# A change to a kernel

A Trainium2 kernel in raw Bass. Each change is traced through the code before it is run; then its result is given, and at the end why.

## The inputs

From the reference program:

~~~python
D_MODEL = 1024
BATCH = 1
SEQ = 256
DEPTH = 2
GDN_HEADS = D_MODEL // 256
GDN_DK = 128
GDN_DV = 128
GDN_CONV = 4
GDN_CHUNK = 64
MOBA_HEADS = D_MODEL // 128
MOBA_DH = 64
MOBA_BLOCK = 256
MOBA_TOPK = 3
MOBA_QCHUNK = 32
ROPE_DIMS = MOBA_DH // 4
ROPE_THETA = 500000.0
GDN_QK_W = GDN_HEADS * GDN_DK
GDN_V_W = GDN_HEADS * GDN_DV
MOBA_W = MOBA_HEADS * MOBA_DH
D_MIX = GDN_V_W + MOBA_W
IN_SPLITS = (GDN_QK_W, GDN_QK_W, GDN_V_W, GDN_HEADS, GDN_HEADS, GDN_V_W, MOBA_W, MOBA_W, MOBA_W)
N_IN = sum(IN_SPLITS)
D_FF = 256 * ((8 * D_MODEL // 3 + 255) // 256)
FFN_CONV = 3
DEEPNORM_ALPHA = (2 * DEPTH) ** 0.25
DEEPNORM_BETA = (8 * DEPTH) ** -0.25
LN_EPS = 1e-5
NORM_EPS = 1e-6
DEPTH_2 = 1
HEAD_DIM = 64
N_DIFF_HEADS = D_MODEL // 2 // (2 * HEAD_DIM)
DIFF_WIDTH = N_DIFF_HEADS * 2 * HEAD_DIM
N_DIL_HEADS = D_MODEL // 2 // HEAD_DIM
DIL_WIDTH = N_DIL_HEADS * HEAD_DIM
MIX_WIDTH = DIFF_WIDTH + DIL_WIDTH
DIL_PATTERNS = ((128, 1), (512, 4), (2048, 16))
def setup_inputs(seed=0):
    out = dict(first_inputs(seed))
    for name, value in second_inputs(seed + 1).items():
        if name != "x":
            out[name + "_2"] = value
    return out
def setup_inputs(seed=0):
    import zlib
    import numpy as np
    out = dict(_drawn_inputs(seed))
    spreads = {}
    factors = {'gdn_norm_g': 5.669,
     'ffn_conv_b': 5.227,
     'norm1_g_2': 2.776,
     'lam_q2_2': 5.885,
     'lam_k2_2': 4.862,
     'subln_g_2': 4.244,
     'norm2_g_2': 3.745,
     'norm_f_g_2': 2.871}
    for name, (base, spread) in spreads.items():
        noise = np.random.default_rng([zlib.crc32(name.encode()), seed]).standard_normal(out[name].shape)
        drawn = base * np.exp(spread * noise) if base else spread * noise
        out[name] = __import__('jax').numpy.asarray(drawn.astype(out[name].dtype))
    for name, factor in factors.items():
        out[name] = (out[name] * factor).astype(out[name].dtype)
    return out
~~~

## The kernel

This version passes the check below. Parts that the changes do not touch are left out, as marked.

~~~python
import numpy as np
from contextlib import ExitStack
import concourse.bass as bass
from concourse import mybir
F32 = mybir.dt.float32
U32 = mybir.dt.uint32
ACT = mybir.ActivationFunctionType
ALU = mybir.AluOpType
AX = mybir.AxisListType
P = 128
S = 256
T = S // P
D = 1024
KT = D // P
# ... lines 15 to 17 left out
CHUNK = 64
FF = 2816
# ... lines 20 to 22 left out
NE, CAP = 16, 32
BUCKETS, BIAS_HEADS = 32, 12
# ... lines 25 to 28 left out
RING = 4
# ... lines 30 to 42 left out
KP = FT // 2
PAIR_AT = [(u, kk, n) for u, n in enumerate(DOWN_PAIRS) for kk in range(n)]
# ... lines 45 to 47 left out
LAST_ORDER = (1, 6, 2, 5, 3, 7, 4)
UNITS_IN_2 = [0, 512, 1024, 1536, 2048, 2560]
GU_RING = 4
# ... lines 51 to 57 stand in the diff
FIRST_PAIR_BANKS = (6, 7)
BLOCK_BANKS = (3, 2)
UP_RING = 3
POOL_PAIRS = 2
UP_PLACE = {1: (0, 0), 2: (0, 1), 6: (0, 2), 5: (0, 3), 3: (1, 0), 7: (1, 1), 4: (1, 2)}
# ... lines 63 to 70 stand in the diff
H2_BANKS = (0, 1, 4, 5)
HID_BANKS, OUT_BANK = (3, 4, 6), (4, 0)
def constants():
    i = np.arange(P)[:, None]
    j = np.arange(P)[None, :]
    same = (i // CHUNK) == (j // CHUNK)
    neg = lambda ok: np.where(ok, 0.0, NEG)
    token, b = i % CHUNK, np.arange(CHUNK)[None, :]
    parts = {
# ... lines 80 to 108 left out
    at, cols = {}, 0
    for name, a in parts.items():
        at[name] = (cols, a.shape[1])
        cols += a.shape[1]
    return np.ascontiguousarray(np.concatenate([np.asarray(a, np.float32) for a in parts.values()], 1)), at
def bias_tables():
    rel = np.arange(-(S - 1), S + 1)
    n = np.abs(rel)
    half, exact = BUCKETS // 2, BUCKETS // 4
# ... lines 118 to 141 left out
def build(nc, a, out, scratch, CAT):
    ctx = ExitStack()
    with ctx:
        free = SBUF_FLOATS
        arena = ctx.enter_context(nc.sbuf_tensor("arena", [P, free], F32))
        banks = ctx.enter_context(nc.psum_tensor("bank", [P, 8 * 512], F32))
        ps = [banks[:, 512 * i:512 * i + 512] for i in range(8)]
        sems = {}
        def sem(name):
            if name not in sems:
                sems[name] = ctx.enter_context(nc.semaphore(name))
            return sems[name]
# ... lines 154 to 158 left out
            def take(self, *dims):
                n = int(np.prod(dims))
                assert self.at + n <= self.hi, (dims, self.at, n, self.hi)
                v = arena[:, self.at:self.at + n]
                self.at += n
                if len(dims) == 2:
                    v = v.rearrange("p (x y) -> p x y", y=dims[1])
                if len(dims) == 3:
                    v = v.rearrange("p (x y z) -> p x y z", y=dims[1], z=dims[2])
                if len(dims) == 4:
                    v = v.rearrange("p (x y z w) -> p x y z w", y=dims[1], z=dims[2], w=dims[3])
                return v
# ... lines 171 to 174 left out
        ident, ones = table("ident"), table("ones")
# ... lines 176 to 178 left out
        mixT = keep.take(KT, S)
# ... lines 180 to 183 left out
        neg_max, exp_sum, inv_sum = keep.take(4, 2), keep.take(4, 2), keep.take(4, 2)
        ring_at = keep.at
        ring = keep.take(RING, SLOT)
# ... lines 187 to 194 stand in the diff
            return v if n is None else v.rearrange("p (k n) -> p k n", n=n)
        layer_scratch = Region(after_ring, free)
        ln_g, ln_b = layer_scratch.take(D), layer_scratch.take(D)
# ... lines 198 to 242 left out
        def down_blocks(i):
            u, kk, n = PAIR_AT[i]
            wt = slot(U_DOWN + u, 1024)
            weights = wt[:, kk, 0:512], wt[:, kk, 512:], wt[:, n + kk, 0:512], wt[:, n + kk, 512:]
            rows = hidT[:, i, 0:P], hidT[:, i, P:S], hidT[:, KP + i, 0:P], hidT[:, KP + i, P:S]
            return (weights, rows) + tuple([y[:, k, :] for k in range(3)] for y in (hidden_sums[i % SUM_RING], weight_sums[i % SUM_RING]))
        second_scratch = Region(after_experts_ring, free)
        gain = second_scratch.take(D)
        c_tiny = second_scratch.take(320)
        bias_dil = Region(second_scratch.at, free).take(2 * H, 3 * P)
        normed_rows = second_scratch.take(T, D)
        out_quarters = second_scratch.take(D // 4)
        after_quarters = second_scratch.take(2 * H * 3 * P - T * D - D // 4)
        gate_up_extra = second_scratch.take(2, FF)
# ... lines 257 to 268 left out
        expert_gate = mix_flat[:, 0:HALF]
        ahead_gate = expert_gate, const[:, CAT["cum"][0]:CAT["cum"][0] + HALF]
        expert_x = xT.rearrange("p x y -> p (x y)")[:, 0:KT * CAP].rearrange("p (k s) -> p k s", s=CAP)
        placing = xT.rearrange("p x y -> p (x y)")[:, 256:512]
        hidden_t = xT.rearrange("p x y -> p (x y)")[:, 512:512 + (HT + 1) * 64].rearrange("p (k s) -> p k s", s=64)
        hidden_flat = xT.rearrange("p x y -> p (x y)")[:, 512:1024]
        ahead_up = {(0, 0): hidden_flat, (0, 1): after_extra, (2, 0): after_quarters[:, 0:384], (2, 1): after_quarters[:, 384:768]}
# ... lines 276 to 281 stand in the diff
            v = c_tiny[:, second_tiny_at[0]:second_tiny_at[0] + n]
            second_tiny_at[0] += n
            assert second_tiny_at[0] <= 320
            return v if len(dims) == 1 else v.rearrange("p (x y) -> p x y", y=dims[1])
        router_w = second_tiny(KT, NE)
        router_gain = second_tiny(KT)
        sum_sq, inv_rms = second_tiny(T), second_tiny(T)
# ... lines 289 to 292 left out
        router, rmax, rsum = second_tiny(T, NE + 1), second_tiny(T), second_tiny(T)
        slots, chosen_pair, places = second_tiny(T, NE + 1), second_tiny(T, 2), second_tiny(2)
# ... lines 295 to 300 left out
        def _(sp):
            sp.sem_inc(sem("rows_used"), ROW_UNITS)
# ... lines 303 to 314 left out
            def stream(l, u, halves, before=None):
                name, value = before or (used(l, u - RING) if u >= RING else used(l - 1, UNITS + u - RING))
                sp.wait_ge(sem(name), value)
                for to_, from_ in halves:
                    sp.dma_start(to_, from_).then_inc(sem(f"slot_in{u % RING}"), 16)
# ... lines 320 to 323 left out
            def rows(w, l, k0, n, u):
# ... lines 325 to 330 left out
            for l in range(DEPTH):
                name, value = used(l - 1, UNITS - RING)
                sp.wait_ge(sem(name), value)
                def first_blocks(lo, hi):
                    return sp.dma_start(slot(0)[:, lo * D:hi * D], a["first_in"][l, :, lo * D:hi * D])
                if l == 0:
                    first_blocks(0, 1).then_inc(sem("first_columns"), 16)
                    sp.dma_start(xT[:, 4:8, :], a["x_t"][:, 4:8, :]).then_inc(sem("xT_in1"), 16)
# ... lines 339 to 342 left out
                for u in (2, 1) + tuple(range(3, len(UNITS_IN))):
                    name = UNITS_IN[u]
                    stream(l, u, columns(a["w_in"], l, OFF[name], AB_COLUMNS if name == "ab" else 512, u))
                    if u == RING - 1:
                        if l:
                            sp.wait_ge(sem("x_rows"), at(l, "x_rows", 2))
                        sp.dma_start(conv_w, a["conv_columns"][l]).then_inc(sem("conv_in"), 16)
                        for i in range(2):
                            for to_, name_ in ((dt_bias, "gdn_dt_bias"), (a_log, "gdn_a_log")):
                                sp.dma_start(to_[CHUNK * i:CHUNK * i + CHUNK, :], a[name_][bass.ds(l, 1), i, :].broadcast_to([CHUNK, PAIRS])).then_inc(sem("small_in"), 16)
                        sp.dma_start(norm_gain, a["gdn_norm_g"][bass.ds(l, 1), :].rearrange("o p -> p o")).then_inc(sem("small_in"), 16)
                        sp.dma_start(ln_g, bcast(a["ln1_g"], l, D)).then_inc(sem("ln1_in"), 16)
                        sp.dma_start(ln_b, bcast(a["ln1_b"], l, D)).then_inc(sem("ln1_in"), 16)
                        if l == 0:
                            for t in range(T):
                                sp.dma_start(x[:, t, :], a["x"][0, t * P:(t + 1) * P, :]).then_inc(sem("x_in"), 16)
                for i in range(2):
                    stream(l, U_OUT + i, rows(a["w_out"], l, 4 * i, 4, U_OUT + i))
                for i in range(11):
# ... lines 362 to 366 left out
                    if i == RING - 1:
                        sp.wait_ge(sem("x_rows"), at(l, "x_rows", 4))
                        sp.dma_start(ln_g, bcast(a["ln2_g"], l, D)).then_inc(sem("ln2_in"), 16)
                        sp.dma_start(ln_b, bcast(a["ln2_b"], l, D)).then_inc(sem("ln2_in"), 16)
                k0 = 0
                for i, n in enumerate(DOWN_PAIRS):
                    s = slot(U_DOWN + i, 1024)
                    low, high = (a["w_down"][bass.ds(l, 1), k * P:(k + n) * P, :].rearrange("o (k p) n -> p (o k) n", p=P) for k in (k0, KP + k0))
                    stream(l, U_DOWN + i, [(s[:, 0:n], low), (s[:, n:2 * n], high)])
                    k0 += n
            for u, c in enumerate(UNITS_IN_2):
                stream(DEPTH, u, columns(a["w_in_2"], 0, c, 512, u), ("projected_2", 2 * (u - RING + 1)) if u >= RING else None)
# ... lines 379 to 405 stand in the diff
            gate_ahead(1)
            up_ahead(0, 1)
# ... lines 408 to 418 stand in the diff
            sp.wait_ge(sem("logits"), T)
            up_ahead(0, 0)
            def stream_gate_up(e, ks, ahead=0):
                for k in ks:
                    sp.wait_ge(sem("gate_up_free"), e * KT + (ahead * KT + k + 1))
                    gate_up(e, k, (k + GU_RING - 1) % GU_RING, ahead)
            def stream_down(e, ks, ahead=0):
                for k in ks:
                    sp.wait_ge(sem("down_free"), e * DOWNS + (ahead * DOWNS + k + 1))
                    down(e, k, ahead)
            for k in range(GU_RING + 1, KT):
                sp.wait_ge(sem("gate_up_free"), k)
                if k > EXTRA + 1:
# ... lines 432 to 445 stand in the diff
            with sp.Fori(1, NE - 2) as e:
                stream_gate_up(e, range(1, KT), 1)
                stream_down(e, range(D_RING), 1)
# ... lines 449 to 455 stand in the diff
                    sp.wait_ge(sem("final_rows"), 2 * t + h + 1)
                    sp.dma_start(out[0, t * P:(t + 1) * P, cs], x[:, t, cs]).then_inc(sem("stored"), 16)
            sp.wait_ge(sem("stored"), 32 * T)
        @block.gpsimd
        def _(pool):
            pool.dma_start(bucket_table[0:BUCKETS + 1, :], a["bias_table"]).then_inc(sem("bias_in"), 16)
            pool.dma_start(bucket_bias[0:BUCKETS, :], a["rel_bias_2"]).then_inc(sem("bias_in"), 16)
# ... lines 463 to 465 left out
            def up_sums(l, j):
                u = U_UP + j // 2
                r, first = u % RING, 16 if u % RING == 0 else 0
                pool.wait_ge(sem(f"slot_in{r}"), l * (UNITS // RING * 32 - first) + 32 * (u // RING + 1) - first)
# ... lines 470 to 481 left out
            def down_sums(l, i):
                u = U_DOWN + PAIR_AT[i][0]
                r, first = u % RING, 16 if u % RING == 0 else 0
                pool.wait_ge(sem(f"slot_in{r}"), l * (UNITS // RING * 32 - first) + 32 * (u // RING + 1) - first)
# ... lines 486 to 516 left out
            pool.dma_start(gain, a["norm1_g_2"].broadcast_to([P, D])).then_inc(sem("gain_in"), 16)
# ... lines 518 to 522 left out
            pool.dma_start(subln_gain, a["subln_g_2"].broadcast_to([P, P])).then_inc(sem("second_small_in"), 16)
            for n, name in enumerate(("lam_q1_2", "lam_k1_2", "lam_q2_2", "lam_k2_2")):
                pool.dma_start(lambda_vectors[:, n, :], a[name].broadcast_to([P, DH])).then_inc(sem("second_small_in"), 16)
            pool.dma_start(router_w, a["w_router_2"][0].rearrange("(k p) e -> p k e", p=P)).then_inc(sem("second_small_in"), 16)
# ... lines 527 to 532 left out
            pool.dma_start(gain, a["norm2_g_2"].broadcast_to([P, D])).then_inc(sem("gain_in"), 16)
            pool.wait_ge(sem("h2_rows"), T)
            pool.dma_start(gain, a["norm_f_g_2"].broadcast_to([P, D])).then_inc(sem("gain_in"), 16)
# ... lines 536 to 550 left out
        def out_read(l, pairs, pi):
            kind = pairs[pi][0]
            done = sum(1 for k_, _ in pairs[:pi + 1] if k_ == kind)
            return (sem("diff_read"), done) if kind == "diff" else (sem("attended_read"), at(l, "attended_read", done))
        @block.tensor
        def _(pe):
# ... lines 557 to 573 left out
            def channels(u, j0, bank, t=None, step=1, half=None):
                w = slot(u, 512)
                lo, n = (0, S) if t is None else (t * P, P)
# ... lines 577 to 581 left out
            def tokens(u, t, bank, half=None):
                w = slot(u, 512)
                for k in range(KT) if half is None else range(KT // 2 * half, KT // 2 * (half + 1)):
                    last = mm(ps[bank][:, :], xT[:, k, t * P:(t + 1) * P], w[:, k, :], start=(k == 0), stop=(k == KT - 1))
                return last
# ... lines 587 to 647 left out
            def attention(l, pairs, at_step={}, after_step={}):
                n = 2 * len(pairs)
                for i in range(n + 4):
                    if i < n:
                        kind, pr = pairs[i // 2]
                        q, k, _, E, PT = attention_operands(kind)
                        banks, before = score_banks(kind, i), i - (2 if kind == "causal" else 1)
# ... lines 655 to 663 left out
                    if 2 <= i < n + 2:
                        b = i - 2
                        kind, pr = pairs[b // 2]
                        E = attention_operands(kind)[3]
# ... lines 668 to 675 left out
                    if i >= 5 and i % 2 == 1:
                        pi = (i - 5) // 2
                        kind, pr = pairs[pi]
                        _, _, v, _, PT = attention_operands(kind)
# ... lines 680 to 698 left out
            def first_channels(j0, bank, t=None):
                w = slot(0).rearrange("p (j k n) -> p j k n", k=KT, n=P)
                lo, n = (0, S) if t is None else (t * P, P)
# ... lines 702 to 726 left out
            for l in range(DEPTH):
# ... lines 728 to 809 left out
                def blocks(t):
# ... lines 811 to 911 left out
                def mix_half(n):
                    m, half = n // 2, n % 2
# ... lines 914 to 1039 left out
            def diff_mix_half(q):
                m, half = q // 2, q % 2
# ... lines 1042 to 1096 left out
            for t in range(T):
                pe.wait_ge(sem("affinities"), t + 1)
                tr(ps[6 + t][0:NE, t * P:(t + 1) * P], router[:, t, 0:NE], ident).then_inc(sem("affinities_transposed"), 1)
            keep_clock(4)
            def token_columns(tokens, ready, bank, done):
# ... lines 1102 to 1104 left out
                last.then_inc(sem(done), 1)
# ... lines 1106 to 1109 left out
            def rows_gathered(done):
                for t in range(T):
                    pe.wait_ge(sem("one_hot"), T * done - T + t + 1)
# ... lines 1113 to 1115 left out
                pe.wait_ge(sem("pair_ready"), done)
# ... lines 1117 to 1119 left out
            def gathered_transposed(done):
                pe.wait_ge(sem("gathered_copied"), done)
                for h in range(2):
                    last = tr(ps[7][:, 256 + h * P:256 + (h + 1) * P], gathered[:, h * P:(h + 1) * P], ident)
                last.then_inc(sem("gathered_transposed"), 1)
            pe.wait_ge(sem("h2_rows"), T)
            rows_gathered(1)
# ... lines 1127 to 1148 stand in the diff
                        for q in range(4):
                            c = (q % 2) * HALF + c0
                            w = weights[:, q // 2, c:c + n]
                            if first and k == EXTRA + 1 and q < 2:
                                w = ahead_gate[q][:, c0:c0 + n]
                            elif first and k == EXTRA + 1 and b != 1:
                                w = ahead_up[b, q % 2]
                            last = mm(ps[b][32 * q:32 * q + 32, 0:n], expert_x[:, k, :], w, start=(k == 0), stop=(k == KT - 1))
                    last.then_inc(sem("gate_up_free"), 1)
                for b, (c0, n) in enumerate(PIECES):
                    pe.wait_ge(sem("expert_hidden"), e * 3 + b + 1)
# ... lines 1160 to 1192 stand in the diff
            def copy_x1T(l, n):
                act.wait_ge(sem("x1_transposed"), at(l, "x1_transposed", 2 * n + 2))
                f(xT[:, 4:8, P:2 * P], ps[7][:, :].rearrange("p (x y) -> p x y", y=P), ACT.Copy).then_inc(sem("x1_copied"), 1)
            def attention(l, pairs, at_step={}, first_in_step={}):
                n = 2 * len(pairs)
                for i in range(n + 5):
                    if i in first_in_step:
                        first_in_step[i]()
                    if i < n:
                        E = attention_operands(pairs[i // 2][0])[3]
# ... lines 1203 to 1209 left out
                    if 2 <= i < n + 2:
                        b = i - 2
                        kind, pr = pairs[b // 2]
                        PT = attention_operands(kind)[4]
# ... lines 1214 to 1228 left out
            for l in range(DEPTH):
# ... lines 1230 to 1238 left out
                def silu(i):
                    act.wait_ge(sem("convolved"), at(l, "convolved", i + 1))
                    v = qkv[:, CONV_CHANNELS[i]:CONV_CHANNELS[i] + 2, :]
                    if i in (2, 3):
                        to_ = v
                    else:
                        by_block = (key_blocks if i < 2 else value_blocks).rearrange("p (c g) i b -> p g i c b", g=PAIRS)
                        to_, v = by_block[:, i % 2], v.rearrange("p i (c b) -> p i c b", b=CHUNK)
                    f(to_, v, ACT.Silu).then_inc(sem("channels_silu"), 1)
                def read(i, dst, func=ACT.Copy):
                    act.wait_ge(sem("projected"), at(l, "projected", i + 1))
                    f(dst, ps[DENSE[i][2]][:, :], func).then_inc(sem("projection_read"), 1)
                def pair_of(y, i):
                    return y[:, 2 * (i % 2):2 * (i % 2) + 2, :].rearrange("p x y -> p (x y)")
                def scaled_rows(dst, scale, bank, half, done):
# ... lines 1254 to 1256 left out
                    last.then_inc(sem(done), 1)
# ... lines 1258 to 1287 left out
                f(q_squares, qkv[:, 0:4, :], ACT.Square).then_inc(sem("squares"), 1)
# ... lines 1289 to 1304 left out
                for half in range(2):
                    act.wait_ge(sem("kv_rows"), at(l, "kv_rows", 3 + half))
# ... lines 1307 to 1366 left out
                if l == DEPTH - 1:
                    act.wait_ge(sem("x_rows"), at(l, "x_rows", 5))
                    f(mix_flat[:, 0:D], x[:, 0, :], ACT.Square, accum_out=sum_sq[:, 0:1])
                    act.drain()
                    f(inv_rms[:, 0:1], sum_sq[:, 0:1], ACT.Sqrt, scale=1.0 / D, bias=norm_eps).then_inc(sem("first_rms_root"), 1)
                layer_norm_root(1, 1)
            L = DEPTH
            def rms(n, t):
                if n == 0:
                    act.wait_ge(sem("x_rows"), at(L, "x_rows", t + 1))
# ... lines 1377 to 1384 stand in the diff
                act.drain()
                f(inv_rms[:, t:t + 1], sum_sq[:, t:t + 1], ACT.Sqrt, scale=1.0 / D, bias=norm_eps).then_inc(sem("rms_root"), 1 if n else 2)
            rms(0, 1)
            copy_x1T(L, 0)
            def copy_projected(n):
                u, i = n // 2, n % 2
                dst = (qaT, kaT, va, qdT, kdT, vd)[u]
# ... lines 1392 to 1409 left out
            attention(L, SECOND_PAIRS, {i: lambda n=n: copy_projected(n) for i, n in SECOND_READS.items()}
                      | {i: lambda pi=pi: diff_squares(pi) for pi, i in enumerate((8, 9, 11))} | {13: diff_roots, 16: lambda: diff_mixed(1)},
                      {15: lambda: diff_mixed(0)})
            def copy_gathered(done):
                act.wait_ge(sem("rows_gathered"), done)
                f(gathered, ps[7][:, 0:256], ACT.Copy).then_inc(sem("gathered_copied"), 1)
            for t in range(T):
                rms(1, t)
            for t in range(T):
# ... lines 1419 to 1425 stand in the diff
                for b, (c0, n) in enumerate(PIECES):
# ... lines 1427 to 1435 stand in the diff
        @block.vector
        def _(v):
            w = nc.vector
            def attention(l, pairs, at_step={}):
                n = 2 * len(pairs)
                for i in range(n + 5):
# ... lines 1442 to 1458 left out
                    if 1 <= i <= n:
                        b = i - 1
                        kind, pr = pairs[b // 2]
                        E = attention_operands(kind)[3]
# ... lines 1463 to 1465 left out
                        if kind == "diff":
# ... lines 1467 to 1470 left out
                            w.scalar_tensor_tensor(E[:, b % 4, 0, :], E[:, b % 4, 0, :], inv_sum[:, b % 4, 0:1], E[:, b % 4, 1, :], ALU.mult, ALU.add).then_inc(sem("probs"), 1)
# ... lines 1472 to 1566 left out
            for l in range(DEPTH):
# ... lines 1568 to 1637 left out
                def half(y, t):
# ... lines 1639 to 1717 left out
                w.scalar_tensor_tensor(out_arg, out_sq, 1.0 / DK, query_eps, ALU.mult, ALU.add).then_inc(sem("output_args"), 1)
# ... lines 1719 to 1725 left out
                def partial(m):
                    v.wait_ge(sem("mix_partial"), at(l, "mix_partial", m + 1))
                    xs = x[:, m // 2, (m % 2) * 512:(m % 2 + 1) * 512]
                    w.scalar_tensor_tensor(xs, xs, ALPHA, ps[m % 2][:, :], ALU.mult, ALU.add).then_inc(sem("partial_added"), 1)
# ... lines 1730 to 1736 left out
                def down_sums(i):
                    u, kk, n = PAIR_AT[i]
                    if kk == 0:
                        r, k = (U_DOWN + u) % RING, (U_DOWN + u) // RING
                        first = 16 if r == 0 else 0
                        v.wait_ge(sem(f"slot_in{r}"), l * (UNITS // RING * 32 - first) + 32 * (k + 1) - first)
# ... lines 1743 to 1768 left out
                def up_summed(j):
                    pair = FIRST_PAIR_BANKS if j == AHEAD else PAIR_BANKS[j % 2]
                    v.wait_ge(sem("up_product"), at(l, "up_product", j + 1))
                    to_ = ps[BLOCK_BANKS[j % 2]].rearrange("p (x y) -> p x y", y=P)
                    first, even, odd_, third = (up_blocks[:, n:n + 1, :] for n in range(4))
# ... lines 1774 to 1782 left out
                    w.tensor_tensor(to_[:, 2:3, :], third, block(pair, 4), ALU.subtract).then_inc(sem("up_summed"), 1)
# ... lines 1784 to 1809 left out
            def rms(n, t, dst, done):
                if n and t == 0:
                    v.wait_ge(sem("gain_in"), 16 * (n + 1))
# ... lines 1813 to 1822 stand in the diff
            v.wait_ge(sem("second_small_in"), 112)
            w.tensor_mul(router_w, router_w, router_gain.unsqueeze(2).broadcast_to([P, KT, NE]))
            w.memset(slots[:, :, NE:NE + 1], 0.0)
            w.memset(router[:, :, NE:NE + 1], 0.0)
            w.tensor_copy(chosen_pair[:, :, 0], table("tok_col"))
            for n in range(2):
                w.tensor_mul(lambda_vectors[:, 2 * n, :], lambda_vectors[:, 2 * n, :], lambda_vectors[:, 2 * n + 1, :])
            w.tensor_scalar(subln_gain, subln_gain, 1.0 - LAMBDA_INIT, None, ALU.mult)
# ... lines 1831 to 1871 left out
            def router_bias(t):
# ... lines 1873 to 1875 left out
                w.tensor_mul(rmax[:, t:t + 1], rmax[:, t:t + 1], inv_rms[:, t:t + 1]).then_inc(sem("router_bias"), 1)
            def affinities(t):
# ... lines 1878 to 1880 left out
                w.tensor_scalar(router[:, t, 0:NE], router[:, t, 0:NE], rsum[:, t:t + 1], None, ALU.mult).then_inc(sem("affinities"), 1)
# ... lines 1882 to 1907 left out
            def one_hot_rows(e):
                for t in range(T):
                    w.tensor_scalar(one_hot[:, t, :], table("slot"), slots[:, t, bass.ds(e, 1)], None, ALU.is_equal).then_inc(sem("one_hot"), 1)
            def tokens(done):
                v.wait_ge(sem("places_found"), done)
                w.tensor_copy(places, ps[2][:, 400:402])
                v.wait_ge(sem("gathered_transposed"), done)
                w.tensor_copy(expert_x.rearrange("p (q h) s -> p h q s", h=2), ps[7][:, 256:512].rearrange("p (h q s) -> p h q s", q=4, s=CAP)).then_inc(sem("expert_tokens"), 1)
            def placing_ready():
                v.drain()
                w.tensor_scalar(placing, table("tok_row"), places[:, 0:1], places[:, 1:2], ALU.is_equal, ALU.mult).then_inc(sem("placing_ready"), 1)
            one_hot_rows(0)
            w.tensor_copy(chosen_pair[:, :, 1:2], router[:, :, 0:1]).then_inc(sem("pair_ready"), 1)
# ... lines 1921 to 1956 stand in the diff
    nc = bacc.Bacc("TRN2", target_bir_lowering=False, num_devices=1)
    consts, cat = constants()
# ... lines 1959 to 1964 stand in the diff
    arrays["first_in"] = np.ascontiguousarray(first.transpose(0, 2, 3, 1, 4).reshape(DEPTH, P, 4 * D))
    taps = [np.asarray(inputs[name]).reshape(DEPTH, -1, P) for name in ("gdn_conv_w", "ffn_conv_w", "ffn_conv_b")]
    arrays["conv_columns"] = np.ascontiguousarray(np.concatenate(taps, 1).transpose(0, 2, 1))
    for name in _INS:
        v = np.ascontiguousarray(inputs[name])
        if name in ("gdn_dt_bias", "gdn_a_log"):
            v = np.ascontiguousarray(v.reshape(DEPTH, PAIRS, 2).transpose(0, 2, 1))
        arrays[name] = v.reshape(1, -1) if v.ndim == 1 else v
# ... lines 1973 to 1978 left out
~~~

## The check

Each version is built for the chip and then run in the instruction-level simulator with its race detector on. The run must end, and the outputs must be finite and agree with the reference within bounds. A version can fail by a data race, a semaphore race, a deadlock, NaN or inf, wrong values, a read of memory that it has not written, or a refusal by the build. The simulator fills memory that was never written with NaN and refuses most reads of bytes that still belong to an earlier tile. The race detector takes semaphore waits and drains, with what follows from them, as order. Queue order serves between TensorE's matmuls and transposes, except in the row-tile case below; on another engine it does not order a compute instruction's write after an earlier compute instruction's read, whatever the distance. It also counts as data races, when nothing orders them, two engines on one PSUM bank and 32-partition quadrant, reads included; two matmuls from different row tiles of one tiling mode into one bank and quadrant; and two Pool instructions in which different Q7 cores both read or both write the same 16 partitions, the cores being counted from each operand's start partition. A wait on an engine's compute instruction covers its earlier compute instructions. Most reads of SBUF or PSUM bytes last written under another tensor's name are refused, padding included.

## Change 1, to the kernel above

~~~diff
--- before.py
+++ after.py
@@ -51,7 +51,11 @@
 HALF = FF // 2
 HT = HALF // P
 PIECES = [(0, 512), (512, 512), (1024, 384)]
-DOWN_CHUNKS = [(1024, 3), (0, 2), (256, 2), (512, 2), (768, 2)]
+DOWN_CHUNKS = [(0, 4), (512, 4), (1024, 3)]
+SPLIT = 1
+LAST_ROWS = [(0, 0, 4), (1, 0, 4), (2, 0, 2), (2, 2, 1)]
+LAST_SLOT = (3, 0, 1)
+LAST_SIGNAL = [(3, 512), (0, 528), (1, 528), (4, 32)]
 D_RING, DOWNS = len(DOWN_CHUNKS), 2 * len(DOWN_CHUNKS)
 UP_BANKS = (0, 1, 4)
 PAIR_BANKS = {0: (4, 5), 1: (0, 1)}
@@ -63,8 +67,6 @@
 SECOND_BANKS = (0, 1, 4, 5, 4, 5, 4, 5, 4, 5, 4, 5)
 SECOND_FILL = {**{i: range(3 * i, 3 * i + 3) for i in range(8)}, 8: (24,), 9: (25,), 10: (26, 27), 11: (28, 29), 12: (30, 31)}
 SECOND_READS = {1: 4, 2: 5, 3: 6, 5: 7, 6: 8, 7: 9, 10: 10, 12: 11}
-FIRST_ORDER = (1, 2, 0, 3, 4)
-FIRST_LAST = max(DOWNS // 2 + FIRST_ORDER.index(b) for b in range(3)) + 1
 AHEAD = 3
 EXTRA = GU_RING
 ROWS_BANKS = (2, 3, 6, 7)
@@ -187,8 +189,7 @@
         after_ring = keep.at
         gate_up_ring = Region(ring_at, free).take(GU_RING, 2, FF)
         down_region = Region(ring_at + GU_RING * 2 * FF, free)
-        down_ring = [down_region.take(r, D) for _, r in DOWN_CHUNKS[1:] + DOWN_CHUNKS[:1]]
-        down_ring = down_ring[-1:] + down_ring[:-1]
+        down_ring = [down_region.take(r, D) for _, r in DOWN_CHUNKS]
         after_experts_ring = down_region.at
         def slot(u, n=None):
             v = ring[:, u % RING, :]
@@ -276,6 +277,8 @@
         hidden = xT.rearrange("p x y -> p (x y)")[:, 1280:1280 + 6 * P].rearrange("p (m n) -> p m n", n=P)
         gathered = mix_flat[:, HALF:HALF + 256]
         one_hot = mix_flat[:, HALF + 256:HALF + 512].rearrange("p (t n) -> p t n", n=P)
+        final_rows_at = [banks[:, D * t:D * t + D] for t in range(T)]
+        last_down = [gate_up_ring[:, s_].rearrange("p g n -> p (g n)")[:, 0:r * D].rearrange("p (r n) -> p r n", n=D) for s_, (_, r) in zip(LAST_SLOT, DOWN_CHUNKS)]
         second_tiny_at = [0]
         def second_tiny(*dims):
             n = int(np.prod(dims))
@@ -379,27 +382,30 @@
             sp.sem_inc(sem("gate_up_free"), GU_RING)
             sp.sem_inc(sem("down_free"), D_RING)
             def gate_up(e, k, slot_, ahead=0):
-                to_ = gate_up_extra if slot_ == EXTRA else gate_up_ring[:, slot_]
-                for n, w in enumerate(("w_gate_2", "w_up_2")):
-                    sp.dma_start(to_[:, n, :], a[w][0, ahead:][bass.ds(e, 1), k * P:(k + 1) * P, :].rearrange("o p n -> (o p) n")
-                                 ).then_inc(sem(f"gu_in{slot_}"), 16)
+                to_ = (gate_up_extra if slot_ == EXTRA else gate_up_ring[:, slot_]).rearrange("p g n -> p (g n)")
+                sp.dma_start(to_, a["gate_up"][ahead:][bass.ds(e, 1), k * P:(k + 1) * P, :].rearrange("o p n -> (o p) n")
+                             ).then_inc(sem(f"gu_in{slot_}"), 16)
             def down(e, j, ahead=0):
                 b = j % D_RING
                 c0, r = DOWN_CHUNKS[b]
                 lo = j // D_RING * HALF + c0
                 sp.dma_start(down_ring[b].rearrange("p r n -> p (r n)"), a["w_down_2"][0, ahead:][bass.ds(e, 1), lo:lo + r * P, :].rearrange("o (p r) n -> (o p) (r n)", p=P)
                              ).then_inc(sem(f"d_in{b}"), 16)
+            def first_down_rows(r0):
+                c0, r = DOWN_CHUNKS[SPLIT]
+                rows_ = a["w_down_2"][0, 0, c0:c0 + r * P, :].rearrange("(p r) n -> p r n", r=r)
+                sp.dma_start(down_ring[SPLIT][:, r0:r0 + 2, :], rows_[:, r0:r0 + 2, :]).then_inc(sem(f"d_in{SPLIT}"), 16)
             def gate_ahead(half):
-                sp.dma_start(ahead_gate[half], a["w_gate_2"][0, 0, (EXTRA + 1) * P:(EXTRA + 2) * P, half * HALF:half * HALF + HALF]).then_inc(sem("gate_ahead_in"), 16)
+                sp.dma_start(ahead_gate[half], a["gate_up"][0, (EXTRA + 1) * P:(EXTRA + 2) * P, half * HALF:half * HALF + HALF]).then_inc(sem("gate_ahead_in"), 16)
             def up_ahead(b, half):
                 c0, n = PIECES[b]
-                lo = half * HALF + c0
-                sp.dma_start(ahead_up[b, half], a["w_up_2"][0, 0, (EXTRA + 1) * P:(EXTRA + 2) * P, lo:lo + n]).then_inc(sem("gate_ahead_in"), 16)
+                lo = FF + half * HALF + c0
+                sp.dma_start(ahead_up[b, half], a["gate_up"][0, (EXTRA + 1) * P:(EXTRA + 2) * P, lo:lo + n]).then_inc(sem("gate_ahead_in"), 16)
             gate_up(0, 4, EXTRA)
             for i in range(2):
                 stream(DEPTH, 6 + i, rows(a["w_out_2"], 0, 4 * i, 4, 6 + i), ("projected_2", 2 * (3 + i)))
-            for k in (0, D_RING - 1):
-                down(0, k)
+            down(0, D_RING - 1)
+            first_down_rows(2)
             sp.wait_ge(sem("projected_2"), 12)
             gate_up(0, 0, 0)
             sp.wait_ge(sem("scores_biased"), at(DEPTH, "scores_biased", 2 * H))
@@ -408,11 +414,10 @@
             sp.wait_ge(sem("attended"), at(DEPTH, "attended", 8))
             gate_up(0, 1, 1)
             gate_up(0, 3, 3)
-            down(0, 1)
+            down(0, 0)
             sp.wait_ge(sem("rows_used"), (DEPTH + 1) * ROW_UNITS + 2)
             gate_up(0, 2, 2)
-            for k in range(2, D_RING - 1):
-                down(0, k)
+            first_down_rows(0)
             gate_ahead(0)
             up_ahead(2, 0)
             up_ahead(2, 1)
@@ -432,14 +437,11 @@
                     gate_up(0, k, (k - 1) % GU_RING)
                     continue
                 c0, n = PIECES[1]
-                w_ = a["w_up_2"][0, 0, k * P:(k + 1) * P, :].rearrange("p (h n) -> p h n", n=HALF)[:, :, c0:c0 + n]
-                sp.dma_start(gate_up_ring[:, 0, 1, :].rearrange("p (h n) -> p h n", n=HALF)[:, :, c0:c0 + n], w_).then_inc(sem("gu_in0"), 32)
-            stream_gate_up(1, range(0, 2))
-            for i, b in enumerate(FIRST_ORDER):
-                sp.wait_ge(sem("down_free"), D_RING + i + 1)
-                down(0, D_RING + b)
-            stream_gate_up(1, range(2, KT))
-            sp.wait_ge(sem("down_free"), D_RING + FIRST_LAST)
+                w_ = a["gate_up"][0, k * P:(k + 1) * P, FF:].rearrange("p (h n) -> p h n", n=HALF)[:, :, c0:c0 + n]
+                sp.dma_start(gate_up_ring[:, 0, 1, :].rearrange("p (h n) -> p h n", n=HALF)[:, :, c0:c0 + n], w_).then_inc(sem("gu_in0"), 16)
+            stream_gate_up(1, range(0, 3))
+            stream_down(0, range(D_RING, DOWNS))
+            stream_gate_up(1, range(3, KT))
             stream_down(1, range(D_RING))
             stream_gate_up(2, range(1))
             stream_down(1, range(D_RING, DOWNS))
@@ -449,7 +451,14 @@
                 stream_gate_up(e, range(1), 2)
                 stream_down(e, range(D_RING, DOWNS), 1)
             stream_gate_up(NE - 1, range(1, KT))
-            stream_down(NE - 1, range(DOWNS))
+            stream_down(NE - 1, range(D_RING))
+            for i, (b, r0, n) in enumerate(LAST_ROWS):
+                if r0 == 0:
+                    sp.wait_ge(sem("gate_up_free"), GU_RING + (NE - 1) * KT + KT // 2 + b + 1)
+                c0, r = DOWN_CHUNKS[b]
+                lo = HALF + c0
+                rows_ = a["w_down_2"][0, NE - 1, lo:lo + r * P, :].rearrange("(p r) n -> p r n", r=r)
+                sp.dma_start(last_down[b][:, r0:r0 + n, :], rows_[:, r0:r0 + n, :]).then_inc(sem(f"gu_in{LAST_SIGNAL[i][0]}"), 16)
             for t in range(T):
                 for h in range(2):
                     cs = slice(h * 512, (h + 1) * 512)
@@ -1127,22 +1136,31 @@
             gathered_transposed(1)
             def keep_clock_on_rows():
                 mm(ps[1][:, :], ident, normed_rows[:, 0, 0:512], start=True, stop=True)
-            def expert(e, first=False):
+            def down_rows(b, half, weights, r0, n, last):
+                c0 = DOWN_CHUNKS[b][0] // P
+                for r in range(r0, r0 + n):
+                    for q in range(4):
+                        done = mm(ps[5][32 * q:32 * q + 32, 0:256], hidden_t[:, c0 + r, 32 * half:32 * half + 32], weights[:, r, 256 * q:256 * q + 256],
+                                  start=(half == 0 and b == 0 and r == 0), stop=(last and r == r0 + n - 1))
+                return done
+            def rows_of_x(t, half):
+                mm(ps[2 * t + half][:, :], ident, x[:, t, 512 * half:512 * half + 512], start=True, stop=False)
+            def expert(e, first=False, last_one=False):
                 pe.wait_ge(sem("expert_tokens"), e + 1)
                 if not first:
                     pe.wait_ge(sem("expert_added"), e * T)
                 for k in range(KT):
                     if first and k == EXTRA:
                         s_, weights = EXTRA, gate_up_extra
-                        pe.wait_ge(sem(f"gu_in{EXTRA}"), 32)
+                        pe.wait_ge(sem(f"gu_in{EXTRA}"), 16)
                     elif first:
                         n = k if k < EXTRA else k - 1
                         s_, weights = n % GU_RING, gate_up_ring[:, n % GU_RING]
-                        pe.wait_ge(sem(f"gu_in{s_}"), 32 * (n // GU_RING + 1))
+                        pe.wait_ge(sem(f"gu_in{s_}"), 16 * (n // GU_RING + 1))
                     else:
                         n = k + GU_RING - 1
                         s_, weights = n % GU_RING, gate_up_ring[:, n % GU_RING]
-                        pe.wait_ge(sem(f"gu_in{s_}"), e * (KT // GU_RING * 32) + 32 * (n // GU_RING))
+                        pe.wait_ge(sem(f"gu_in{s_}"), e * (KT // GU_RING * 16) + 16 * (n // GU_RING))
                     if first and k == EXTRA + 1:
                         pe.wait_ge(sem("gate_ahead_in"), 6 * 16)
                     for b, (c0, n) in enumerate(PIECES):
@@ -1160,33 +1178,37 @@
                     for m in (2 * b, 2 * b + 1):
                         last = tr(ps[HID_BANKS[b]][:, (m % 2) * P:(m % 2 + 1) * P], hidden[:, m, :], ident)
                     last.then_inc(sem("expert_hidden_transposed"), 1)
-                for j in range(DOWNS):
-                    half, b = j // D_RING, FIRST_ORDER[j % D_RING] if first else j % D_RING
-                    c0, n = DOWN_CHUNKS[b]
+                for j in range(D_RING if last_one else DOWNS):
+                    half, b = j // D_RING, j % D_RING
                     if half == 0:
-                        pe.wait_ge(sem("expert_hidden_copied"), e * 3 + c0 // 512 + 1)
-                    if j > D_RING + 1:
+                        pe.wait_ge(sem("expert_hidden_copied"), e * 3 + b + 1)
+                    if j > D_RING:
                         keep_clock_on_rows()
-                    pe.wait_ge(sem(f"d_in{b}"), e * 32 + 16 * (half + 1))
-                    for r in range(n):
-                        for q in range(4):
-                            last = mm(ps[5][32 * q:32 * q + 32, 0:256], hidden_t[:, c0 // P + r, 32 * half:32 * half + 32], down_ring[b][:, r, 256 * q:256 * q + 256],
-                                      start=(j == 0 and r == 0), stop=(j == DOWNS - 1 and r == n - 1))
-                    last.then_inc(sem("down_free"), 1)
-                    if j == D_RING - 1:
+                        keep_clock_on_rows()
+                    pe.wait_ge(sem(f"d_in{b}"), e * 32 + 16 * (half + 1) + (16 if b == SPLIT else 0))
+                    down_rows(b, half, down_ring[b], 0, DOWN_CHUNKS[b][1], j == DOWNS - 1).then_inc(sem("down_free"), 1)
+                    if j == D_RING - 1 and not last_one:
                         rows_gathered(e + 2)
                     if j == D_RING:
                         gathered_transposed(e + 2)
+                if last_one:
+                    for i, (b, r0, n) in enumerate(LAST_ROWS):
+                        rows_of_x(i // 2, i % 2)
+                        pe.wait_ge(sem(f"gu_in{LAST_SIGNAL[i][0]}"), LAST_SIGNAL[i][1])
+                        last = down_rows(b, 1, last_down[b], r0, n, i == len(LAST_ROWS) - 1)
+                    last.then_inc(sem("down_free"), D_RING)
                 pe.wait_ge(sem("placing_ready"), e + 1)
                 pe.wait_ge(sem("expert_out"), 2 * e + 2)
                 for t in range(T):
-                    for q in range(4):
+                    for q in (0, 2, 1, 3) if last_one else range(4):
                         rows = slice(32 * q, 32 * q + 32)
-                        last = mm(ps[OUT_BANK[t] + q][:, 0:256], placing[rows, t * P:(t + 1) * P], out_quarters[rows, :], start=True, stop=True)
+                        to_ = ps[2 * t + q // 2][:, q % 2 * 256:q % 2 * 256 + 256] if last_one else ps[OUT_BANK[t] + q][:, 0:256]
+                        last = mm(to_, placing[rows, t * P:(t + 1) * P], out_quarters[rows, :], start=not last_one, stop=True)
                     last.then_inc(sem("expert_placed"), 1)
             expert(0, True)
-            with pe.Fori(1, NE) as e:
+            with pe.Fori(1, NE - 1) as e:
                 expert(e)
+            expert(NE - 1, last_one=True)
         @block.scalar
         def _(act):
             f = nc.scalar.activation
@@ -1377,8 +1399,11 @@
                 elif n == 1:
                     act.wait_ge(sem("second_rows"), t + 1)
                 else:
-                    act.wait_ge(sem("expert_added"), NE * T - T + t + 1)
-                f(normed_rows[:, t, :], x[:, t, :], ACT.Square, accum_out=sum_sq[:, t:t + 1])
+                    act.wait_ge(sem("expert_placed"), NE * T - T + t + 1)
+                if n == 2:
+                    f(normed_rows[:, t, :], final_rows_at[t], ACT.Square, accum_out=sum_sq[:, t:t + 1])
+                else:
+                    f(normed_rows[:, t, :], x[:, t, :], ACT.Square, accum_out=sum_sq[:, t:t + 1])
                 if n == 1:
                     act.wait_ge(sem("h2_transposed"), 2 * t + 1)
                     f(xT[:, 0:4, t * P:(t + 1) * P], ps[H2_BANKS[2 * t]][:, :].rearrange("p (x y) -> p x y", y=P), ACT.Copy).then_inc(sem("h2_copied"), 1)
@@ -1419,7 +1444,7 @@
                 act.wait_ge(sem("router_bias"), t + 1)
                 f(router[:, t, 0:NE], ps[2 + t][:, 0:NE], ACT.Exp, scale=inv_rms[:, t:t + 1], bias=rmax[:, t:t + 1], accum_out=rsum[:, t:t + 1]).then_inc(sem("router_exps"), 1)
             copy_gathered(1)
-            with act.Fori(0, NE) as e:
+            def expert(e, last_one=False):
                 for b, (c0, n) in enumerate(PIECES):
                     act.wait_ge(sem("gate_up_free"), GU_RING + e * KT + KT)
                     f(expert_gate[0:64, c0:c0 + n], ps[b][0:64, 0:n], ACT.Silu).then_inc(sem("expert_silu"), 1)
@@ -1427,9 +1452,13 @@
                     act.wait_ge(sem("expert_hidden_transposed"), e * 3 + b + 1)
                     last = f(hidden_t[:, 4 * b:4 * b + 4, :], ps[HID_BANKS[b]][:, 0:S].rearrange("p (x y) -> p x y", y=64), ACT.Copy)
                     last.then_inc(sem("expert_hidden_copied"), 1)
-                copy_gathered(e + 2)
+                if not last_one:
+                    copy_gathered(e + 2)
                 act.wait_ge(sem("down_free"), e * DOWNS + DOWNS + D_RING)
                 f(out_quarters[0:64, :], ps[5][0:64, 0:256], ACT.Copy).then_inc(sem("expert_out"), 1)
+            with act.Fori(0, NE - 1) as e:
+                expert(e)
+            expert(NE - 1, last_one=True)
             f(root_table, ln_eps, ACT.Sqrt)
             for t in range(T):
                 rms(2, t)
@@ -1813,10 +1842,12 @@
                 v.wait_ge(sem("rms_root"), 2 * n + t + 1)
                 w.reciprocal(inv_rms[:, t:t + 1], inv_rms[:, t:t + 1])
                 v.drain()
-                parts = 2 if n == 2 else 1
-                for h in range(parts):
-                    cs = slice(h * D // parts, (h + 1) * D // parts)
-                    w.scalar_tensor_tensor(dst[:, t, cs], x[:, t, cs], inv_rms[:, t:t + 1], gain[:, cs], ALU.mult, ALU.mult).then_inc(sem(done), 1)
+                if n < 2:
+                    w.scalar_tensor_tensor(dst[:, t, :], x[:, t, :], inv_rms[:, t:t + 1], gain, ALU.mult, ALU.mult).then_inc(sem(done), 1)
+                    return
+                for h in range(2):
+                    cs = slice(h * 512, h * 512 + 512)
+                    w.scalar_tensor_tensor(dst[:, t, cs], final_rows_at[t][:, cs], inv_rms[:, t:t + 1], gain[:, cs], ALU.mult, ALU.mult).then_inc(sem(done), 1)
             L = DEPTH
             rms(0, 1, normed_rows, "h1_rows")
             copy_x1T(L, 0)
@@ -1921,36 +1952,38 @@
             tokens(1)
             w.memset(hidden[64:P, 5, :], 0.0)
             v.drain()
-            def expert(e):
-                one_hot_rows(e + 1)
-                w.tensor_copy(chosen_pair[:, :, 1:2], router[:, :, bass.ds(e + 1, 1)]).then_inc(sem("pair_ready"), 1)
+            def expert(e, last_one=False):
+                if not last_one:
+                    one_hot_rows(e + 1)
+                    w.tensor_copy(chosen_pair[:, :, 1:2], router[:, :, bass.ds(e + 1, 1)]).then_inc(sem("pair_ready"), 1)
                 placing_ready()
                 for b, (c0, n) in enumerate(PIECES):
                     v.wait_ge(sem("expert_silu"), e * 3 + b + 1)
                     for odd in range(2):
                         m = 2 if odd == 0 or b < 2 else 1
-                        if b < 2:
-                            blocks = lambda y: y.rearrange("p (s n r) -> p r s n", n=P, r=2)[:, odd, :, :]
-                        else:
-                            blocks = lambda y: y.rearrange("p (n r) -> p r n", r=3)[:, odd::2, :]
+                        blocks = lambda y: y.rearrange("p (n r) -> p r n", n=P)[:, odd::2, :]
                         last = w.tensor_mul(hidden[64 * odd:64 * odd + 64, 2 * b:2 * b + m, :], blocks(expert_gate[0:64, c0:c0 + n]), blocks(ps[b][64:P, 0:n]))
                     last.then_inc(sem("expert_hidden"), 1)
-                tokens(e + 2)
+                if not last_one:
+                    tokens(e + 2)
                 v.wait_ge(sem("down_free"), e * DOWNS + DOWNS + D_RING)
                 w.tensor_copy(out_quarters[64:P, :], ps[5][64:P, 0:256]).then_inc(sem("expert_out"), 1)
+                if last_one:
+                    return
                 for t in range(T):
                     v.wait_ge(sem("expert_placed"), e * T + t + 1)
                     xs = x[:, t, :].rearrange("p (q n) -> p q n", q=4)
                     w.tensor_add(xs, xs, banks[:, 512 * OUT_BANK[t]:512 * OUT_BANK[t] + 2048].rearrange("p (q n) -> p q n", q=4)[:, :, 0:256]).then_inc(sem("expert_added"), 1)
                 v.drain()
-            with v.Fori(0, NE) as e:
+            with v.Fori(0, NE - 1) as e:
                 expert(e)
+            expert(NE - 1, last_one=True)
             for t in range(T):
                 rms(2, t, x, "final_rows")
 _INS = ["x", "w_in", "gdn_a_log", "gdn_dt_bias", "gdn_norm_g", "w_out", "ln1_g", "ln1_b", "w_up",
         "w_down", "ln2_g", "ln2_b", "norm1_g_2", "w_in_2", "lam_q1_2", "lam_k1_2",
-        "lam_q2_2", "lam_k2_2", "subln_g_2", "w_out_2", "rel_bias_2", "norm2_g_2", "w_router_2", "w_gate_2",
-        "w_up_2", "w_down_2", "norm_f_g_2"]
+        "lam_q2_2", "lam_k2_2", "subln_g_2", "w_out_2", "rel_bias_2", "norm2_g_2", "w_router_2",
+        "w_down_2", "norm_f_g_2"]
 def kernel(**inputs):
     import concourse.bacc as bacc
     from concourse.bass_utils import run_bass_kernel_spmd
@@ -1959,6 +1992,7 @@
     table, takes = bias_tables()
     arrays = {"consts": consts, "bias_table": table, "takes": takes}
     arrays["norm2_columns"] = np.ascontiguousarray(np.asarray(inputs["norm2_g_2"]).reshape(KT, P).T)
+    arrays["gate_up"] = np.concatenate([np.asarray(inputs["w_gate_2"])[0], np.asarray(inputs["w_up_2"])[0]], 2)
     rows = np.asarray(inputs["x"])[0]
     arrays["x_t"] = np.ascontiguousarray(rows.T.reshape(KT, P, S).transpose(1, 0, 2))
     first = np.asarray(inputs["w_in"])[:, :, OFF["k"]:OFF["k"] + 512].reshape(DEPTH, KT, P, 4, P)
~~~

### Trace

1. Hunks in order.
 - Constants: `DOWN_CHUNKS` becomes three chunks of 4, 4 and 3 rows, so `D_RING` = 3 and `DOWNS` = 6. `LAST_ROWS`, `LAST_SLOT` and `LAST_SIGNAL` are new.
 - `FIRST_ORDER` goes; the down ring is laid out in plain order.
 - New views: `final_rows_at` (PSUM banks 0-3) and `last_down` (gate/up ring slots).
 - SP: one DMA per gate/up slot from `a["gate_up"]`, 16 on `gu_in*`; chunk 1 split in expert 0's first half; new prefetch order; last expert's second half goes to gate/up slots.
 - PE: `down_rows`, `rows_of_x`, halved `gu_in` waits, a peeled last expert that accumulates onto x in banks 0-3.
 - ACT and DVE: peeled last expert, final norm reads PSUM; `blocks` is uniform.
 - Host: `arrays["gate_up"]` is concatenated; two inputs leave `_INS`.

2. Gate/up counts. In expert 0, slot 0 gets k=0 (16) and k=5 (32). PE at k=5 has n=4 and waits 16*2 = 32. Slot 3 gets only k=3 (16). `gu_in4` is waited at 16. Expert 1, k=0: n=3, wait 32+0 = 32, given as 16+16. k=1: n=4, slot 0, wait 48 = 32+16. k=5: n=8, wait 64. A middle trip e=7, k=4: n=7, slot 3, wait 224+16 = 240; given 16 + 6*32 + 32 = 240. The counts agree.

3. Last signals. After expert 15, `gu_in3` = 16+15*32 = 496, so the next DMA gives 512. `gu_in0` and `gu_in1` are 32+480 = 512, so 528. `gu_in4` is 16, so 32. These match `LAST_SIGNAL = [(3, 512), (0, 528), (1, 528), (4, 32)]`.

4. Are those slots free when overwritten? The waits are 4+120+4+b+1 = 129, 130, 131. PE reaches 129 after k=4 (slot 3), 130 after k=5 (slot 0), 131 after k=6 (slot 1). `LAST_SLOT = (3, 0, 1)` agrees. A slot is 5632 floats and takes at most 4096.

5. Down counts. `d_in1` gets two DMAs of 16 for expert 0's first half, and the wait adds 16 for `b == SPLIT`: 32, then 48, then 64 for expert 1. `d_in0`: 16, 32, 48. `down_free` starts at 3; `stream_down(0, range(3, 6))` waits 4, 5, 6, the completions of j=0, 1, 2. Expert 1 waits 7, 8, 9, the completions of j=3, 4, 5. For expert 15, PE gives 3+90+3 = 96, then `then_inc(sem("down_free"), D_RING)` makes 99; ACT and DVE wait 90+6+3 = 99.

6. Can SP and PE block each other? SP issues gate/up of expert 1 for k=0..2 (waits 9, 10, 11; PE done 5, 6, 7), then second-half down of expert 0, then k=3..7 with waits 12..16. PE needs only slots already issued at each of these. In the loop e=1..13, expert e+1 is 2..14, and `stream_gate_up(e, range(1), 2)` reaches 15. The tail issues k=1..7 for 15 and three downs. No cycle appears.

7. Prefetch places. The old ring had chunk 1 at rows 0-1, 2 at 2-3, 3 at 4-5, 4 at 6-7 and 0 at 8-10. Now `down(0, 2)` fills rows 8-10 and `first_down_rows(2)` rows 6-7 at the old early time. `down(0, 0)` fills rows 0-3 after `attended`; rows 2-3 used to come after the `rows_used` wait. What holds those 2048 floats at that time is in lines 257 to 268, left out. This stays an open doubt.

8. Block order. The DMA gives partition p row c0+4p+r. `blocks` with n=128 picks r = odd, odd+2; the transpose puts 64*odd in the columns, and the copy gives hidden_t index 4b+2m+odd = 4b+r. `c0 // P + r` is 4b+r. For b=2, r=0..2 and the memset hidden upper half covers r=3. The values agree.

9. Last expert's banks before accumulation. `rows_of_x` writes banks 0, 1, 2, 3 with `start=True, stop=False`. Banks 0-2 held gate/up results, read before `expert_hidden`; bank 3 held transposes, copied before `expert_hidden_copied`, which PE waits on for all three b. x was last updated under `expert_added`, waited at 15*T = 30. So the seeds are sound, and they go through PE with the clear flag as the Trainium skill (PSUM) asks for a nonzero seed.

10. Placement matmuls in the last expert. The operands are `placing[rows, ...]` and `out_quarters[rows, :]`, with `rows = slice(32 * q, 32 * q + 32)`. Each is therefore a K=32 matmul on row tile q, with 128 output partitions, all four quadrants. The target is `ps[2 * t + q // 2][:, q % 2 * 256:q % 2 * 256 + 256]`. For t=0: q=0 goes to bank 0, columns 0-255, row tile 0; q=2 to bank 1, row tile 64; q=1 to bank 0, columns 256-511, row tile 32; q=3 to bank 1, row tile 96.

11. Does anything order q=0 before q=1? Between them stands only the q=2 matmul, on another row tile with no wait. The semaphore increment is on the last one, q=3. The order (0, 2, 1, 3) spaces the pair by one issue, which is no completion order: the Trainium skill (TensorE) says matmuls on distinct row groups run concurrently, starts about 4 ns apart. Disjoint columns do not help, since the Trainium skill (PSUM) makes the collision one of bank and quadrant, and lists two TensorE writes from different row tiles of one tiling mode as raising it. The check names the same pair as a race. The old lines used `ps[OUT_BANK[t] + q]`, a bank of its own per q, and had no such pair. The finding holds for banks 0, 1, 2 and 3.

12. Remaining places. The rows_of_x matmuls use the full array, a different mode from the 32-row tiles. The final norm: ACT waits `expert_placed` 30+t+1, squares banks 2t and 2t+1, and DVE reads the same banks after `rms_root`; ACT then works on the other two banks. One PSUM input per DVE instruction is legal. The `last_one` branches drop `tokens`, `one_hot_rows`, `rows_gathered` and `copy_gathered` together, so no wait is orphaned. Declaration of `gate_up` from `arrays` is in left-out lines.

13. Weighing. The semaphore arithmetic and the data layout close. The shared bank between row tiles q=0 and q=1 (and q=2 and q=3) exists on every schedule, in the last expert. The early fill of rows 2-3 is only possible, and would also be a data race. The forecast is a data race in PSUM.

Verdict before the run: it fails with a data race (chance of passing: 17 in 100).

### Result

The version failed with a data race.

~~~text
PsumBankConflict: PSUM bank conflict (core 0): PE WRITE(bank) and the earlier PE WRITE(bank) both use PSUM bank 0, partitions 0-31, and nothing orders them: the earlier instruction is PE instruction #6735 and engine PE is only synchronized with PE instructions through #6734. PSUM collision: two Tensor Engine matmuls from different row tiles (stationary operands at SBUF partitions 0 and 32, tiling mode 32x128) write the same PSUM bank quadrant (partitions 0-127 and 0-127) without ordering. The PE array runs different row tiles of one tiling mode concurrently; on trn2 this is NRT error 1004 (PSUM_COLLISION) at 4 or more fp32 columns per matmul and silently wrong sums at 1-2 columns.
Prior Instruction I-5621 :  PE Matmult wait:S[expert_out]>=32 out=[dt.float32@bank_set:[[4096, 128], [1, 256]]] in=[dt.float32@arena_set+45701:[[53200, 32], [1, 256]], dt.float32@arena_set+4622:[[53200, 32], [1, 128]]] start_tensor_calc=False stop_tensor_calc=True tile_size=(32, 128) tile_position=(0, 0) 
Current Instruction I-5623 :  PE Matmult out=[dt.float32@bank_set+256:[[4096, 128], [1, 256]]] in=[dt.float32@arena_set+1748101:[[53200, 32], [1, 256]], dt.float32@arena_set+1707022:[[53200, 32], [1, 128]]] start_tensor_calc=False stop_tensor_calc=True tile_size=(32, 128) tile_position=(32, 0) 
~~~

## Why change 1 failed

Another version passed the same check. Against the failing version:

~~~diff
--- before.py
+++ after.py
@@ -55,6 +55,7 @@
 SPLIT = 1
 LAST_ROWS = [(0, 0, 4), (1, 0, 4), (2, 0, 2), (2, 2, 1)]
 LAST_SLOT = (3, 0, 1)
+LAST_X = (((0, 0), (0, 1)), ((0, 2), (0, 3)), ((1, 0),), ((1, 1),))
 LAST_SIGNAL = [(3, 512), (0, 528), (1, 528), (4, 32)]
 D_RING, DOWNS = len(DOWN_CHUNKS), 2 * len(DOWN_CHUNKS)
 UP_BANKS = (0, 1, 4)
@@ -277,7 +278,7 @@
         hidden = xT.rearrange("p x y -> p (x y)")[:, 1280:1280 + 6 * P].rearrange("p (m n) -> p m n", n=P)
         gathered = mix_flat[:, HALF:HALF + 256]
         one_hot = mix_flat[:, HALF + 256:HALF + 512].rearrange("p (t n) -> p t n", n=P)
-        final_rows_at = [banks[:, D * t:D * t + D] for t in range(T)]
+        final_rows_at = [banks[:, 0:2048].rearrange("p (q n) -> p q n", q=4)[:, :, 0:256], banks[:, 512 * 6:512 * 8].rearrange("p (q n) -> p q n", q=4)]
         last_down = [gate_up_ring[:, s_].rearrange("p g n -> p (g n)")[:, 0:r * D].rearrange("p (r n) -> p r n", n=D) for s_, (_, r) in zip(LAST_SLOT, DOWN_CHUNKS)]
         second_tiny_at = [0]
         def second_tiny(*dims):
@@ -1143,8 +1144,11 @@
                         done = mm(ps[5][32 * q:32 * q + 32, 0:256], hidden_t[:, c0 + r, 32 * half:32 * half + 32], weights[:, r, 256 * q:256 * q + 256],
                                   start=(half == 0 and b == 0 and r == 0), stop=(last and r == r0 + n - 1))
                 return done
-            def rows_of_x(t, half):
-                mm(ps[2 * t + half][:, :], ident, x[:, t, 512 * half:512 * half + 512], start=True, stop=False)
+            def rows_of_x(t, q):
+                if t == 0:
+                    mm(ps[q][:, 0:256], ident, x[:, t, 256 * q:256 * q + 256], start=True, stop=False)
+                else:
+                    mm(ps[6 + q][:, :], ident, x[:, t, 512 * q:512 * q + 512], start=True, stop=False)
             def expert(e, first=False, last_one=False):
                 pe.wait_ge(sem("expert_tokens"), e + 1)
                 if not first:
@@ -1193,17 +1197,30 @@
                         gathered_transposed(e + 2)
                 if last_one:
                     for i, (b, r0, n) in enumerate(LAST_ROWS):
-                        rows_of_x(i // 2, i % 2)
+                        for t, q in LAST_X[i]:
+                            rows_of_x(t, q)
                         pe.wait_ge(sem(f"gu_in{LAST_SIGNAL[i][0]}"), LAST_SIGNAL[i][1])
                         last = down_rows(b, 1, last_down[b], r0, n, i == len(LAST_ROWS) - 1)
                     last.then_inc(sem("down_free"), D_RING)
                 pe.wait_ge(sem("placing_ready"), e + 1)
                 pe.wait_ge(sem("expert_out"), 2 * e + 2)
+                def place(t, q, to_, start, stop=True):
+                    rows = slice(32 * q, 32 * q + 32)
+                    return mm(to_, placing[rows, t * P:(t + 1) * P], out_quarters[rows, :], start=start, stop=stop)
+                if last_one:
+                    for q in range(4):
+                        last = place(0, q, ps[q][:, 0:256], False)
+                    last.then_inc(sem("expert_placed"), 1)
+                    for odd in range(2):
+                        for b in range(2):
+                            last = place(1, 2 * b + odd, ps[6 + b][:, 256 * odd:256 * odd + 256], False, odd == 1)
+                        last.then_inc(sem("expert_placed"), 1)
+                        if odd == 0:
+                            pe.wait_ge(sem("expert_placed"), NE * T)
+                    return
                 for t in range(T):
-                    for q in (0, 2, 1, 3) if last_one else range(4):
-                        rows = slice(32 * q, 32 * q + 32)
-                        to_ = ps[2 * t + q // 2][:, q % 2 * 256:q % 2 * 256 + 256] if last_one else ps[OUT_BANK[t] + q][:, 0:256]
-                        last = mm(to_, placing[rows, t * P:(t + 1) * P], out_quarters[rows, :], start=not last_one, stop=True)
+                    for q in range(4):
+                        last = place(t, q, ps[OUT_BANK[t] + q][:, 0:256], True)
                     last.then_inc(sem("expert_placed"), 1)
             expert(0, True)
             with pe.Fori(1, NE - 1) as e:
@@ -1399,9 +1416,9 @@
                 elif n == 1:
                     act.wait_ge(sem("second_rows"), t + 1)
                 else:
-                    act.wait_ge(sem("expert_placed"), NE * T - T + t + 1)
+                    act.wait_ge(sem("expert_placed"), NE * T - T + 2 * t + 1)
                 if n == 2:
-                    f(normed_rows[:, t, :], final_rows_at[t], ACT.Square, accum_out=sum_sq[:, t:t + 1])
+                    f(normed_rows[:, t, :].rearrange("p (q n) -> p q n", q=4), final_rows_at[t], ACT.Square, accum_out=sum_sq[:, t:t + 1])
                 else:
                     f(normed_rows[:, t, :], x[:, t, :], ACT.Square, accum_out=sum_sq[:, t:t + 1])
                 if n == 1:
@@ -1847,7 +1864,8 @@
                     return
                 for h in range(2):
                     cs = slice(h * 512, h * 512 + 512)
-                    w.scalar_tensor_tensor(dst[:, t, cs], final_rows_at[t][:, cs], inv_rms[:, t:t + 1], gain[:, cs], ALU.mult, ALU.mult).then_inc(sem(done), 1)
+                    to_, gain_ = (y.rearrange("p (q n) -> p q n", q=2) for y in (dst[:, t, cs], gain[:, cs]))
+                    w.scalar_tensor_tensor(to_, final_rows_at[t][:, 2 * h:2 * h + 2, :], inv_rms[:, t:t + 1], gain_, ALU.mult, ALU.mult).then_inc(sem(done), 1)
             L = DEPTH
             rms(0, 1, normed_rows, "h1_rows")
             copy_x1T(L, 0)
~~~

The last expert's placement matmuls use `rows = slice(32 * q, 32 * q + 32)` for both operands, so each q is its own row tile. They write `ps[2 * t + q // 2][:, q % 2 * 256:q % 2 * 256 + 256]`. For t=0, q=0 takes bank 0 columns 0-255 and q=1 takes columns 256-511 of the same bank. The order `(0, 2, 1, 3)` puts only q=2 between them, with no wait.

The message names exactly this pair: I-5621 at tile_position (0, 0), waiting on `expert_out` at 2*15+2 = 32, and I-5623 at (32, 0), output offset 256. The pairs q=2/q=3 and those of t=1 have the same form.

The deciding rule is in the message and on the PSUM page: matmuls of different row tiles of one tiling mode may not write one bank and quadrant unordered, even in disjoint columns. With 256 fp32 columns, the chip raises error 1004, so a chip is harmed too.

The repair cures it. For t=0 each q has `ps[q]`. For t=1, q=0 and q=2 go to banks 6 and 7, then `pe.wait_ge(sem("expert_placed"), NE * T)` waits for 30+1+1 = 32 before q=1 and q=3 reuse them. `LAST_X`, `rows_of_x`, `final_rows_at` and the readers follow this layout; ACT now waits for 31 and 33. Earlier, `ps[OUT_BANK[t] + q]` gave every row tile its own bank within each t.

The trace in hindsight. Steps 10 and 11 decided it, naming the tiles, bank 0 and the lacking wait as the message does. One statement of step 8 is false. Step 8: "The DMA gives partition p row c0+4p+r" holds for the two chunks of 4 rows only; `(1024, 3)` gives 1024+3p+r, and `blocks` splits its 384 columns with r=3, so its conclusion stands. The semaphore counts of steps 2 to 6 recount correctly.

Step 7 rested on left-out lines: the early fill of ring rows 2-3 with `down(0, 0)`. The passing version keeps those lines, so the simulator finds no fault there; the chip is not run. The declaration of `gate_up`, left open in step 12, is settled likewise: both versions built.

To carry over. When K=32 matmuls of one tiling mode on different row tiles are repacked into fewer PSUM banks, list bank and quadrant per tile and require a completion wait or an explicit drain between any two that share both; disjoint columns or one matmul in between give no order.
